# A change to a kernel

A Trainium2 kernel in raw Bass. Each change is traced through the code before it is run; then its result is given, and at the end why.

## The inputs

From the reference program:

~~~python
D_MODEL = 1024
BATCH = 1
SEQ = 2048
DEPTH = 2
GRID_W = 64
CTX_LEN = 256
HEAD_DIM = 64
N_Q_HEADS = 12
N_KV_HEADS = 4
Q_PER_KV = N_Q_HEADS // N_KV_HEADS
ATTN_W = N_Q_HEADS * HEAD_DIM
KV_W = N_KV_HEADS * HEAD_DIM
ROPE_THETA = 10000.0
ROPE_PAIRS = HEAD_DIM // 4
Q_BLOCK = 128
N_FGROUPS = 4
FGROUP_W = 64
FNET_W = N_FGROUPS * FGROUP_W
EVEN_MIX_W = ATTN_W + FNET_W
EVEN_IN_W = 2 * ATTN_W + 2 * KV_W + 2 * FNET_W
EVEN_SPLITS = [ATTN_W, 2 * ATTN_W, 2 * ATTN_W + KV_W, 2 * ATTN_W + 2 * KV_W, 2 * ATTN_W + 2 * KV_W + FNET_W]
MLSTM_HEADS = 4
MLSTM_HEAD_DIM = 256
MLSTM_W = MLSTM_HEADS * MLSTM_HEAD_DIM
CHUNK = 128
N_GATES = 4 * MLSTM_HEADS
ODD_IN_W = 5 * MLSTM_W + N_GATES
ODD_SPLITS = [MLSTM_W, 2 * MLSTM_W, 3 * MLSTM_W, 4 * MLSTM_W, 5 * MLSTM_W]
N_EVEN = (DEPTH + 1) // 2
N_ODD = DEPTH // 2
ALPHA = (2.0 * DEPTH) ** 0.25
BETA = (8.0 * DEPTH) ** -0.25
EPS = 1e-6
kernel_name = 'hybrid_gqa_fnet_mlstm_prefix_dit'
_drawn_inputs = setup_inputs
def setup_inputs(seed: int = 0) -> dict:
    key = jax.random.key(seed)
    ks = jax.random.split(key, 17)
    nrm = lambda k, shape, std: jax.random.normal(k, shape, jnp.float32) * std
    lin = jnp.linspace(3.0, 6.0, MLSTM_HEADS, dtype=jnp.float32)
    zer = jnp.zeros((MLSTM_HEADS,), jnp.float32)
    gate_base = jnp.concatenate([zer, lin, zer, lin])
    return {
        'x': nrm(ks[0], (BATCH, SEQ, D_MODEL), 1.0),
        'c': nrm(ks[1], (BATCH, D_MODEL), 1.0),
        'ctx': nrm(ks[2], (BATCH, CTX_LEN, D_MODEL), 1.0),
        'c_ctx': nrm(ks[3], (D_MODEL,), 1.0),
        'ada_w': nrm(ks[4], (DEPTH, D_MODEL, 3 * D_MODEL), 0.5 * D_MODEL ** -0.5),
        'ada_b': nrm(ks[5], (DEPTH, 3 * D_MODEL), 0.02),
        'post_ln_gain': 1.0 + nrm(ks[6], (DEPTH, D_MODEL), 0.02),
        'post_ln_bias': nrm(ks[7], (DEPTH, D_MODEL), 0.02),
        'even_w_in': nrm(ks[8], (N_EVEN, D_MODEL, EVEN_IN_W), D_MODEL ** -0.5),
        'even_q_gain': 1.0 + nrm(ks[9], (N_EVEN, HEAD_DIM), 0.02),
        'even_k_gain': 1.0 + nrm(ks[10], (N_EVEN, HEAD_DIM), 0.02),
        'even_f_gain': 1.0 + nrm(ks[11], (N_EVEN, N_FGROUPS, FGROUP_W), 0.02),
        'even_w_fmix': nrm(ks[12], (N_EVEN, N_FGROUPS, FGROUP_W, FGROUP_W), FGROUP_W ** -0.5),
        'even_w_out': nrm(ks[13], (N_EVEN, EVEN_MIX_W, D_MODEL), BETA * EVEN_MIX_W ** -0.5),
        'odd_w_in': nrm(ks[14], (N_ODD, D_MODEL, ODD_IN_W), D_MODEL ** -0.5),
        'odd_gate_bias': gate_base + nrm(ks[15], (N_ODD, N_GATES), 0.1),
        'odd_w_out': nrm(ks[16], (N_ODD, MLSTM_W, D_MODEL), BETA * MLSTM_W ** -0.5),
    }
def setup_inputs(seed=0):
    import zlib
    import numpy as np
    out = dict(_drawn_inputs(seed))
    spreads = {}
    factors = {'even_q_gain': 8.0, 'even_k_gain': 8.0, 'even_f_gain': 21.807}
    for name, (base, spread) in spreads.items():
        noise = np.random.default_rng([zlib.crc32(name.encode()), seed]).standard_normal(out[name].shape)
        drawn = base * np.exp(spread * noise) if base else spread * noise
        out[name] = __import__('jax').numpy.asarray(drawn.astype(out[name].dtype))
    for name, factor in factors.items():
        out[name] = (out[name] * factor).astype(out[name].dtype)
    return out
~~~

## The kernel

This version passes the check below. Parts that the changes do not touch are left out, as marked.

~~~python
from contextlib import ExitStack
import numpy as np
import concourse.bass as bass
from concourse import mybir
F32 = mybir.dt.float32
F32R = mybir.dt.float32r
ALU = mybir.AluOpType
ACT = mybir.ActivationFunctionType
AX = mybir.AxisListType
P = 128
D = 1024
KD = D // P
SEQ, CTX = 2048, 256
T = SEQ + CTX
NT = T // P
# ... lines 16 to 19 left out
NQ, NKV = 12, 4
# ... lines 21 to 25 left out
CH = 512
# ... lines 27 to 33 left out
VW = HD
class Memory:
# ... lines 36 to 39 left out
    def ps(self, name, shape=(P, 512)):
        return self.stack.enter_context(self.nc.psum_tensor(name, list(shape), F32))
# ... lines 42 to 64 left out
def modulation(nc, m, a, s, keep):
# ... lines 66 to 73 left out
    pcol = m.ps("mod_pcol")
    prow = [m.ps(f"mod_prow{i}") for i in range(2)]
# ... lines 76 to 92 left out
    with nc.Block() as block:
# ... lines 94 to 135 left out
        def _(pe):
            pe.wait_ge(rows_done, 2)
            nr = 0
            for n in range(2 * NCH):
                l, c = n // NCH, n % NCH
                pe.wait_ge(w_ld[n % 2], 16 * (n // 2 + 1))
                if c < 4:
                    if l == 1 and c == 0:
                        pe.wait_ge(col_done, 1)
                    for j in range(4):
                        t = 4 * c + j
                        for k in range(KD):
                            mm = nc.tensor.matmul(pcol[:, 2 * t:2 * t + 2], wbuf[:, n % 2, k, j * P:(j + 1) * P], sil[:, k, :],
                                                  start=(k == 0), stop=(k == KD - 1))
                    mm.then_inc(col_mm, 1)
                else:
                    for src in range(2 - l):
                        if nr >= 2:
                            pe.wait_ge(row_done, nr - 1)
                        for k in range(KD):
                            mm = nc.tensor.matmul(prow[nr % 2][:], sil_row[:, src, k, :], wbuf[:, n % 2, k, :], start=(k == 0), stop=(k == KD - 1))
                        mm.then_inc(row_mm, 1)
# ... lines 158 to 163 left out
def projections(nc, m, a, s, keep, layer):
# ... lines 165 to 168 left out
    GATED = (3, 6)[layer]
    NAR = CH if L0 else CH // 2
# ... lines 171 to 174 left out
    K, RING, NST, NACC, PIECES, NX = len(steps), 2, 3, 3, 2, 3
# ... lines 176 to 183 left out
    x = m.sb(tag + "x", [P, NX, D])
    stats, mv, rstd = m.sb(tag + "stats", [P, 2, 2, 6]), m.sb(tag + "mv", [P, 2, 2]), m.sb(tag + "rstd", [P, 2, 1])
    half, eps, warm = m.sb(tag + "half", [P, 1]), m.sb(tag + "eps", [P, 1]), m.sb(tag + "warm", [P, 1])
    tp = [m.ps(tag + f"tp{i}", (P, 2, 512)) for i in range(2)]
    acc = [m.ps(tag + f"acc{i}") for i in range(NACC)]
    if not L0:
# ... lines 190 to 192 left out
        gacc = m.ps(tag + "gacc")
# ... lines 194 to 198 left out
    x_ld, stats_done, var_done, rstd_done, xn_done = m.sem(tag + "x_ld", NX), m.sem(tag + "stats_d"), m.sem(tag + "var"), m.sem(tag + "rstd_d"), m.sem(tag + "xn")
    ready, tr_done, hf_dve, hf_act = m.sem(tag + "ready"), m.sem(tag + "tr"), m.sem(tag + "hf_dve"), m.sem(tag + "hf_act")
    w_ld, w_hi, w_lo = m.sem(tag + "w_ld"), m.sem(tag + "w_hi"), m.sem(tag + "w_lo")
    hi_done, lo_done, mm_done = m.sem(tag + "hi"), m.sem(tag + "lo"), m.sem(tag + "mm")
# ... lines 203 to 218 left out
    with nc.Block() as block:
        @block.sync
        def _(sp):
            def load_x(n):
                if n >= NX:
                    sp.wait_ge(tr_done, n - NX + 1)
                sp.dma_start(x[:, n % NX, :], x_src[n * P:(n + 1) * P, :]).then_inc(x_ld[n % NX], 16)
            for n in range(NX):
                load_x(n)
            for k, (c, t) in enumerate(steps):
                if c == 0 and t == 0:
                    load_x(NX)
# ... lines 231 to 236 left out
                at, width = (c * CH, CH) if L0 or c < GATED else (GATED * CH + (c - GATED) * NAR, NAR)
                sp.dma_start(out[t * P:(t + 1) * P, at:at + width], stage[:, k % NST, 0:width]).then_inc(stored[k % NST], 16)
# ... lines 239 to 244 left out
        def _(act):
# ... lines 246 to 297 left out
            for k, (c, t) in enumerate(steps):
# ... lines 299 to 303 left out
                if by_act[k]:
# ... lines 305 to 307 left out
                    nc.scalar.activation(stage[:, k % NST, :], acc[k % NACC][:], ACT.Silu if c else ACT.Copy).then_inc(out_act, 1)
# ... lines 309 to 313 left out
                elif c >= GATED:
                    act.wait_ge(mm_done, k + 1)
                    evicted(act, k - 1)
                    nc.scalar.activation(sg[:], acc[k % NACC][:], ACT.Sigmoid).then_inc(sg_done, 1)
# ... lines 318 to 353 left out
        def _(dve):
            V = nc.vector
            def statistics(n):
                p = n % 2
                dve.wait_ge(x_ld[n % NX], 16 * (n // NX) + 16)
                if n >= 2:
                    dve.wait_ge(rstd_done, n - 1)
                for h in range(2):
                    V.bn_stats(stats[:, p, h, :], x[:, n % NX, h * 512:(h + 1) * 512]).then_inc(stats_done, 1)
# ... lines 363 to 366 left out
            def normalise(n):
                p = n % 2
                dve.wait_ge(rstd_done, n + 1)
                V.tensor_scalar(x[:, n % NX, :], x[:, n % NX, :], mv[:, p, 0:1], rstd[:, p, :], ALU.subtract, ALU.mult).then_inc(xn_done, 1)
# ... lines 371 to 383 left out
            def out_of_psum(k):
# ... lines 385 to 391 left out
                if c < GATED:
                    V.tensor_copy(st, acc[k % NACC][:]).then_inc(out_done, 1)
                else:
                    i = k - first_of[GATED]
                    dve.wait_ge(sg_done, i + 1)
                    V.tensor_tensor(st[:, NAR:], acc[k % NACC][:, NAR:], sg[:, NAR:], ALU.mult).then_inc(sgz_done, 1)
# ... lines 398 to 422 left out
        def _(pe):
            def turned(n):
# ... lines 425 to 428 left out
                for k in range(KD):
                    tr = nc.tensor.transpose(tp[n % 2][:, k // 4, (k % 4) * P:(k % 4 + 1) * P], x[:, n % NX, k * P:(k + 1) * P], keep["ident"][:])
# ... lines 431 to 433 left out
            for k, (c, t) in enumerate(steps):
# ... lines 435 to 440 left out
                for i in range(KD):
                    if k == first_of[c] and i % KP == 0:
                        piece_low(pe, PIECES * c + i // KP)
                    mm = split_mm(nc, acc[k % NACC][:], h_hi[:, r, i, :], h_lo[:, r, i, :], whi[:, c % 2, i, :], wlo[:, c % 2, i, :], i == 0, i == KD - 1)
                mm.then_inc(mm_done, 1)
                if not L0 and c == 0:
# ... lines 447 to 450 left out
                    for i in range(KD):
                        mm = split_mm(nc, gacc[:, 0:P], wg_hi[:, i, :], wg_lo[:, i, :], h_hi[:, r, i, :], h_lo[:, r, i, :], i == 0, i == KD - 1)
                    mm.then_inc(g_mm, 1)
# ... lines 454 to 457 left out
def over_turns(eng, count, before, body, after=None):
# ... lines 459 to 473 left out
def heads(nc, m, a, s, keep, kres, vres):
    NHD, NU, NR_RAW = NQ + NKV, FW // HD, 3
    NS = NHD + NU
# ... lines 477 to 480 left out
    sq = m.sb("hd_sq", [P, NS, HD])
    ss, root, near, rs = m.sb("hd_ss", [P, NS]), m.sb("hd_root", [P, NS]), m.sb("hd_near", [P, NS]), m.sb("hd_rs", [P, 2, NS])
# ... lines 483 to 491 left out
    tp = [m.ps(f"hd_tp{i}") for i in range(NGR)]
# ... lines 493 to 500 left out
    with nc.Block() as block:
# ... lines 502 to 524 left out
        def _(act):
# ... lines 526 to 539 left out
            def out_of_psum(n):
                p = n % 2
                for g in range(NGR):
# ... lines 543 to 546 left out
                    dst = qt[:, p, 4 * g:4 * g + 4, :] if g < 3 else kres[:, 4 * (g - 3):4 * (g - 3) + 4, n * P:(n + 1) * P]
# ... lines 548 to 569 left out
        def _(pool):
# ... lines 571 to 580 left out
            for n in range(NT):
# ... lines 582 to 586 left out
                for i, (lo, hi) in enumerate(SPLIT):
                    x2 = raw[:, n % NR_RAW, lo * HD:hi * HD].rearrange("p (h d) -> p h d", d=HD)[:, :, 32:64]
                    nc.gpsimd.tensor_tensor(px2[:, :, lo:hi, :], x2.unsqueeze(1).broadcast_to([P, 2, hi - lo, 32]),
                                            table[:, p, :, 2 * i + 1, :].unsqueeze(2).broadcast_to([P, 2, hi - lo, 32]), ALU.mult).then_inc(px2_done, 1)
# ... lines 591 to 609 left out
        def _(dve):
# ... lines 611 to 618 left out
            V.tensor_scalar(gf[:], gf[:], 2.0 * float(HD) ** 0.5, None, ALU.mult).then_inc(g_done, 1)
            def low_part(n):
                p = n % 2
                dve.wait_ge(hi_done, 2 * n + 2)
                V.tensor_tensor(parts[:, p, 0:NQ, HD:P], rot[:, p, 0:NQ, :], parts[:, p, 0:NQ, 0:HD].bitcast(F32), ALU.subtract).then_inc(lo_done, 1)
                V.tensor_tensor(parts[:, p, NHD:, 0:HD], rot[:, p, NQ:NHD, :], parts[:, p, NQ:NHD, 0:HD].bitcast(F32), ALU.subtract).then_inc(lo_done, 1)
            for n in range(NT):
                p = n % 2
                dve.wait_ge(table_done, n + 1)
                if n:
                    dve.wait_ge(r1_done, n)
                    dve.wait_ge(r2_done, n)
                for i, (lo, hi) in enumerate(SPLIT):
                    x1 = raw[:, n % NR_RAW, lo * HD:hi * HD].rearrange("p (h d) -> p h d", d=HD)[:, :, 0:32]
                    V.tensor_tensor(px1[:, :, lo:hi, :], x1.unsqueeze(1).broadcast_to([P, 2, hi - lo, 32]),
                                    table[:, p, :, 2 * i, :].unsqueeze(2).broadcast_to([P, 2, hi - lo, 32]), ALU.mult).then_inc(px1_done, 1)
                dve.wait_ge(sq_done, 2 * n + 2)
                if n:
                    dve.wait_ge(root_done, n)
                    dve.wait_ge(near_done, 3 * n)
                V.tensor_reduce(ss[:], sq[:], AX.X, ALU.add).then_inc(ss_done, 1)
                if n:
                    low_part(n - 1)
                dve.wait_ge(root_done, n + 1)
                if n >= 2:
                    dve.wait_ge(rot_done, n - 1)
                    dve.wait_ge(un_half, n - 1)
                V.reciprocal(near[:], root[:]).then_inc(near_done, 1)
                dve.wait_ge(near_done, 3 * n + 1)
                V.scalar_tensor_tensor(near[:], ss[:], HD * EPS, near[:], ALU.add, ALU.mult).then_inc(near_done, 1)
                dve.wait_ge(near_done, 3 * n + 2)
                V.tensor_tensor(near[:], near[:], root[:], ALU.add).then_inc(near_done, 1)
                dve.wait_ge(near_done, 3 * n + 3)
                V.reciprocal(rs[:, p], near[:]).then_inc(rs_done, 1)
                dve.wait_ge(px1_done, 2 * n + 2)
                dve.wait_ge(px2_done, 2 * n + 2)
                if n:
                    dve.wait_ge(rot_done, n)
                V.tensor_tensor(turn[:, :, 0:32], px1[:, 0], px2[:, 1], ALU.subtract).then_inc(r1_done, 1)
                dve.wait_ge(r1_done, n + 1)
                dve.wait_ge(r2_done, n + 1)
                dve.wait_ge(rs_done, n + 1)
                if n >= 2:
                    dve.wait_ge(lo_done, 2 * n - 2)
                V.tensor_tensor(rot[:, p], turn[:], rs[:, p, 0:NHD].unsqueeze(2).broadcast_to([P, NHD, HD]), ALU.mult).then_inc(rot_done, 1)
            low_part(NT - 1)
        @block.tensor
        def _(pe):
            pe.wait_ge(fixed_done, 3)
            for n in range(NT):
                p = n % 2
                pe.wait_ge(lo_done, 2 * n + 2)
                for g in range(NGR):
                    if n:
                        pe.wait_ge(tr_out[g], n)
                    for i in range(4):
                        tr = nc.tensor.transpose(tp[g][:, i * P:(i + 1) * P], parts[:, p, 4 * g + i, :].bitcast(F32), keep["ident"][:])
                    tr.then_inc(tr_done[g], 1)
def attention(nc, m, a, s, keep, kres, vres, tag, q0, nq, nb, nk):
    W = nq * P
    NP, NB = nk // 2, QPK * nb
    LAT = NP > 1
    TOTAL = NKV * NB
    RING, QB = 6, 2 if LAT else TOTAL
    U = 3 if LAT else 1
    C = NP // U
    spans = [(x, min(512, nk * P - x)) for x in range(0, nk * P, 512)]
    NS = len(spans)
    NX = nq * NS
    AHEAD = (2, 2, 2, 2, 2, 2, 2, 2, 0) if LAT else (0,)
    EXTRA = 2
    IN_DVE, IN_POOL = (0, 1, 3), (2, 5, 4, 6, 7, 8)
    qa, qb = m.sb(tag + "qa", [P, QB, W], F32R), m.sb(tag + "qb", [P, QB, W], F32R)
    qx = m.sb(tag + "qx", [P, QB, W], F32R) if LAT else qa
    e = m.sb(tag + "e", [P, RING, 2, W])
    mx = m.sb(tag + "mx", [P, NX])
    negm = m.sb(tag + "negm", [P, QB, nq], F32R)
    acc_d, acc_p = m.sb(tag + "acc_d", [P, 2, W]), m.sb(tag + "acc_p", [P, 2, W])
    asum, ot = m.sb(tag + "asum", [P, 2, W]), m.sb(tag + "ot", [P, 2, W])
    rden = m.sb(tag + "rden", [P, nq])
# ... lines 699 to 706 stand in the diff
    st_mm, e_done, pv_mm = m.sem(tag + "st_mm"), m.sem(tag + "e"), m.sem(tag + "pv_mm")
    add_d, add_p, comb_done, asum_done = (m.sem(tag + x) for x in ("add_d", "add_p", "comb", "asum"))
    ot_done, fold_mm, rden_done, o_done = (m.sem(tag + x) for x in ("ot", "fold_mm", "rden", "o"))
    stored = m.sem(tag + "stored", 2)
    fixed = lambda n: isinstance(n, int)
    def over_blocks(eng, body):
        if not LAT:
            for n in range(TOTAL):
                body(n // NB, n, n, n, (n + 1) // NB)
            return
        V = NB // 2
        for g in range(NKV):
            lead = 2 if g == 0 else 1
            for x in range(2 * lead):
                body(g, NB * g + x, x % 2, V * g + x // 2, g)
            with eng.Fori(lead, V - 1) as v:
                for p in range(2):
                    body(g, v * 2 + (NB * g + p), p, v + V * g, g)
            for p in range(2):
                n = NB * g + NB - 2 + p
                body(g, n, p, n // 2, g + p if n < TOTAL - 1 else None)
    use = lambda n, v: (v if LAT else 0)
    pair = lambda p, j: (NP * p + j) % RING
    prev_p = lambda p, back: (p - back) % 2 if LAT else p - back
    with nc.Block() as block:
        @block.sync
        def _(sp):
            sp.dma_start(fold[:], a["fold"]).then_inc(fold_ld, 16)
            def load_x(n, p):
                h = n // nb
                cols = bass.ds((q0 + (n % nb) * nq) * P, W)
                sp.dma_start(qx[:, p, :].bitcast(F32), s["q"][bass.ds(h, 1), :, cols].rearrange("h p n -> p (h n)")).then_inc(x_ld[p], 16)
            def load(n, p):
                h = n // nb
                cols = bass.ds((q0 + (n % nb) * nq) * P, W)
                sp.dma_start(qa[:, p, :].bitcast(F32), s["q"][bass.ds(h, 1), :, cols].rearrange("h p n -> p (h n)")).then_inc(q_ld[p], 16)
                sp.dma_start(qb[0:HD, p, :].bitcast(F32), s["q"][bass.ds(h, 1), 0:HD, cols].rearrange("h p n -> p (h n)")).then_inc(q_ld[p], 16)
            def row(n, p):
                sp.wait_ge(negm_done, n + 1)
                if fixed(n) and n == 0:
                    sp.wait_ge(zero_done, 1)
                for i in range(nq):
                    sp.dma_start(qb[HD:HD + 1, p, i * P:(i + 1) * P].bitcast(F32), negm[:, p, i:i + 1].bitcast(F32)).then_inc(row_ld[p], 16)
            def store(n, p):
                sp.wait_ge(o_done, n + 1)
                h = n // nb
                rows = bass.ds((q0 + (n % nb) * nq) * P, W)
                sp.dma_start(s["attn"][rows, bass.ds(h * HD, HD)].rearrange("(t p) d -> p t d", p=P), o[:, p % 2]).then_inc(stored[p % 2], 16)
            for n in range(QB):
                if LAT:
                    load_x(n, n)
                load(n, n)
            row(0, 0)
            if not LAT:
                for n in range(1, TOTAL):
                    row(n, n)
            def body(g, n, p, v, nxt):
                more = LAT and not (fixed(n) and n + 2 >= TOTAL)
                if more:
                    sp.wait_ge(sx_mm, (n + 1) * NX)
                    load_x(n + 2, p)
                if LAT and nxt is not None:
                    row(n + 1, 1 - p)
                if not (fixed(n) and n == 0):
                    store(n - 1, prev_p(p, 1))
                if more:
                    sp.wait_ge(st_mm, (n + 1) * NP)
                    load(n + 2, p)
            over_blocks(sp, body)
            store(TOTAL - 1, TOTAL - 1)
            for i in range(2):
                sp.wait_ge(stored[i], 16 * (TOTAL // 2))
        @block.scalar
        def _(act):
            def weights(n, p, j):
                k = n * NP + j
                act.wait_ge(st_mm, k + 1)
                if not (fixed(k) and k < RING):
                    act.wait_ge(pv_mm, k - RING + 1)
                    if not LAT:
                        act.wait_ge(asum_done, k - RING + 1)
                    else:
                        old, b = (j - RING, n) if j >= RING else (j + NP - RING, n - 1)
                        if old in IN_DVE:
                            act.wait_ge(add_d, b * 2 + max(IN_DVE.index(old), 1))
                        else:
                            act.wait_ge(add_p, b * 5 + max(IN_POOL.index(old), 1))
                nc.scalar.activation(e[:, pair(p, j), :, :], st[(NP * p + j) % 2][:, :, 0:W], ACT.Exp).then_inc(e_done, 1)
            def out(n, p):
                act.wait_ge(pv_mm, (n + 1) * NP)
                if not (fixed(n) and n < 2):
                    act.wait_ge(fold_mm, n - 1)
                nc.scalar.activation(ot[:, p % 2, :], acc[:, 0:W], ACT.Copy).then_inc(ot_done, 1)
            def body(g, n, p, v, nxt):
                if not (fixed(n) and n == 0):
                    out(n - 1, prev_p(p, 1))
                for j in range(NP):
                    weights(n, p, j)
            over_blocks(act, body)
            out(TOTAL - 1, TOTAL - 1)
        @block.gpsimd
        def _(pool):
            nc.gpsimd.memset(ones[:], 1.0).then_inc(ones_done, 1)
            def sums(n, p):
                pool.wait_ge(e_done, n * NP + 6)
                if not (fixed(n) and n == 0):
                    pool.wait_ge(asum_done, n)
                nc.gpsimd.tensor_tensor(acc_p[:], e[:, pair(p, 2)], e[:, pair(p, 5)], ALU.add).then_inc(add_p, 1)
                for i, j in enumerate(IN_POOL[2:]):
                    pool.wait_ge(e_done, n * NP + j + 1)
                    pool.wait_ge(add_p, n * 5 + i + 1)
                    nc.gpsimd.tensor_tensor(acc_p[:], acc_p[:], e[:, pair(p, j)], ALU.add).then_inc(add_p, 1)
                pool.wait_ge(add_d, n * 2 + 2)
                pool.wait_ge(add_p, n * 5 + 5)
                nc.gpsimd.tensor_tensor(acc_p[:], acc_p[:], acc_d[:], ALU.add).then_inc(comb_done, 1)
                pool.wait_ge(comb_done, n + 1)
                if not (fixed(n) and n < 2):
                    pool.wait_ge(fold_mm, n - 1)
                nc.gpsimd.tensor_tensor(asum[:, p % 2, :], acc_p[:, 0, :], acc_p[:, 1, :], ALU.add).then_inc(asum_done, 1)
            def body(g, n, p, v, nxt):
                if LAT:
                    sums(n, p)
            if LAT:
                over_blocks(pool, body)
        @block.vector
        def _(dve):
            V = nc.vector
            V.memset(qb[HD:P].bitcast(F32), 0.0).then_inc(zero_done, 1)
            def maxima(n, p, x):
# ... lines 836 to 842 stand in the diff
                    dve.wait_ge(row_ld[p], v * (16 * nq))
                V.tensor_reduce(negm[:, p, :], mx[:].rearrange("p (s c) -> p s c", s=nq), AX.X, ALU.max, negate=True).then_inc(negm_done, 1)
            def add(n, p, i):
                dve.wait_ge(e_done, n * NP + IN_DVE[i + 1] + 1)
                if i == 0:
                    if not (fixed(n) and n == 0):
                        dve.wait_ge(comb_done, n)
                    V.tensor_tensor(acc_d[:], e[:, pair(p, 0)], e[:, pair(p, 1)], ALU.add).then_inc(add_d, 1)
                else:
                    dve.wait_ge(add_d, n * 2 + i)
                    V.tensor_tensor(acc_d[:], acc_d[:], e[:, pair(p, IN_DVE[i + 1])], ALU.add).then_inc(add_d, 1)
            def norm(n, p, v):
                dve.wait_ge(fold_mm, n + 1)
                V.reciprocal(rden[:], fo[:, 0:nq * (HD + 1)].rearrange("p (s d) -> p s d", s=nq)[:, :, HD]).then_inc(rden_done, 1)
                dve.wait_ge(rden_done, n + 1)
                if not (fixed(n) and n < 2):
                    dve.wait_ge(stored[p % 2], v * 16)
                V.tensor_tensor(o[:, p % 2], fo[:, 0:nq * (HD + 1)].rearrange("p (s d) -> p s d", s=nq)[:, :, 0:HD],
                                rden[:].unsqueeze(2).broadcast_to([P, nq, HD]), ALU.mult).then_inc(o_done, 1)
            def body(g, n, p, v, nxt):
                started = not (fixed(n) and n == 0)
                if not LAT:
                    dve.wait_ge(e_done, n + 1)
                    if n >= 2:
                        dve.wait_ge(fold_mm, n - 1)
                    V.tensor_tensor(asum[:, p % 2, :], e[:, pair(p, 0), 0, :], e[:, pair(p, 0), 1, :], ALU.add).then_inc(asum_done, 1)
                    if started:
                        norm(n - 1, p - 1, (n - 1) // 2)
                    return
                x = 0
                def some(count):
                    nonlocal x
                    if nxt is not None:
                        for i in range(x, x + count):
                            maxima(n + 1, 1 - p, i)
                        x += count
                for j in range(NP):
                    if j and j % C == 0:
                        some(EXTRA)
                        add(n, p, j // C - 1)
                    some(AHEAD[j])
                    if j == 7 and nxt is not None:
                        bias(n + 1, 1 - p, v + p)
                    if j == 8 and started:
                        norm(n - 1, 1 - p, v - 1 + p)
            for n in range(1 if LAT else TOTAL):
                for x in range(NX):
                    maxima(n, n, x)
                bias(n, n, 0)
            over_blocks(dve, body)
            norm(TOTAL - 1, TOTAL - 1, (TOTAL - 1) // 2)
        @block.tensor
        def _(pe):
            mm = nc.tensor.matmul
# ... lines 897 to 907 stand in the diff
                    pe.wait_ge(q_ld[p], (v + 1) * 32 if LAT else 32)
                    pe.wait_ge(row_ld[p], (v + 1) * (16 * nq) if LAT else 16 * nq)
                if not (fixed(k) and k < 2):
                    pe.wait_ge(e_done, k - 1)
                dst = st[(NP * p + j) % 2]
                for t in range(2):
                    keys = slice((2 * j + t) * P, (2 * j + t + 1) * P)
                    mm(dst[:, t, 0:W], kres[:, g, keys], qa[:, p, :], start=True, stop=False)
                    y = mm(dst[:, t, 0:W], kres[:, NKV + g, keys], qb[:, p, :], start=False, stop=True)
                y.then_inc(st_mm, 1)
            def values(g, n, p, j):
                pe.wait_ge(e_done, n * NP + j + 1)
                if j == 0 and not (fixed(n) and n == 0):
                    pe.wait_ge(ot_done, n)
                for t in range(2):
                    y = mm(acc[t * HD:(t + 1) * HD, 0:W], vres[:, 2 * j + t, g, :], e[:, pair(p, j), t, :], start=(j == 0), stop=(j == NP - 1))
                y.then_inc(pv_mm, 1)
            def folded(n, p):
                pe.wait_ge(ot_done, n + 1)
# ... lines 927 to 932 stand in the diff
                    y = mm(fo[:, at + HD:at + HD + 1], asum[:, p % 2, cols], ones[:], start=True, stop=True)
                y.then_inc(fold_mm, 1)
            def body(g, n, p, v, nxt):
                started = not (fixed(n) and n == 0)
                last_g = (n - 1) // NB if fixed(n) else g
                if not LAT:
                    scores(g, n, p, 0, 0)
                    if started:
                        values(last_g, n - 1, p - 1, 0)
                    if n >= 2:
                        folded(n - 2, p - 2)
                    return
                x = 0
                def some(count):
                    nonlocal x
                    if nxt is not None:
                        for i in range(x, x + count):
                            high_scores(n + 1, 1 - p, v + p, nxt, i)
                        x += count
                for j in range(NP):
                    if j == 0 and started:
                        for i in range(NP - C, NP):
                            values(last_g, n - 1, 1 - p, i)
                    if j and j % C == 0:
                        some(EXTRA)
                        for i in range(j - C, j):
                            values(g, n, p, i)
                    some(AHEAD[j])
                    scores(g, n, p, v, j)
                    if j == 7 and started:
                        folded(n - 1, 1 - p)
            pe.wait_ge(fold_ld, 16)
            pe.wait_ge(ones_done, 1)
            for n in range(1 if LAT else TOTAL):
                for x in range(NX):
                    high_scores(n, n, 0, n // NB, x)
            over_blocks(pe, body)
            n = TOTAL - 1
            if LAT:
                for j in range(NP - C, NP):
                    values(NKV - 1, n, 1, j)
                folded(n, 1)
            else:
                values(NKV - 1, n, n, 0)
                folded(n - 1, n - 1)
                folded(n, n)
class OutWeights:
    def __init__(self, nc, m, layer, w):
        tag = f"ow{layer}_"
        self.nc, self.w, self.tag = nc, w, tag
        self.whi, self.wlo = m.sb(tag + "whi", [P, KD, D], F32R), m.sb(tag + "wlo", [P, KD, D], F32R)
        self.wst = m.sb(tag + "wst", [P, D])
    def signals(self, m):
        self.ld, self.hi, self.lo = (m.sem(self.tag + x) for x in ("ld", "hi", "lo"))
    def load(self, eng, k):
        eng.wait_ge(self.lo, k)
        eng.dma_start(self.wst[:], self.w[bass.ds(k * P, P), :]).then_inc(self.ld, 16)
    def high_part(self, act, k):
        act.wait_ge(self.ld, k * 16 + 16)
        self.nc.scalar.activation(self.whi[:, k, :], self.wst[:], ACT.Copy).then_inc(self.hi, 1)
    def low_part(self, pool, k):
        pool.wait_ge(self.hi, k + 1)
        self.nc.gpsimd.tensor_tensor(self.wlo[:, k, :], self.wst[:], self.whi[:, k, :].bitcast(F32), ALU.subtract).then_inc(self.lo, 1)
def fourier(nc, m, a, s, keep, out_weights):
    jobs = ((0, CT, "dft_ctx"), (CT, LT, "dft_lat"))
    H = LT // 2
    u = m.sb("fo_u", [P, NT, FW])
    ev, od = m.sb("fo_ev", [P, H - 1, FW]), m.sb("fo_od", [P, H - 1, FW])
    z = m.sb("fo_z", [P, H + 1 + 2, 3, FW])
    tabs = [m.sb("fo_" + name, [P, 2, R, P]) for _, R, name in jobs]
    head_tab, mix = m.sb("fo_head", [P, 2, P]), m.sb("fo_mix", [P, 2, P])
    g12 = m.sb("fo_g", [P, 2, 2, P])
    yt = m.sb("fo_yt", [P, 2, 4, P])
    o = m.sb("fo_o", [P, 2, FW])
    pg, py, po = m.ps("fo_pg"), [m.ps(f"fo_py{i}") for i in range(2)], [m.ps(f"fo_po{i}") for i in range(2)]
    ld, chain, z_done = m.sem("fo_ld"), m.sem("fo_chain"), m.sem("fo_z_done")
    g_mm, g_done = m.sem("fo_g_mm"), m.sem("fo_g_done")
    y_mm, y_out, o_mm, o_out, stored = m.sem("fo_y_mm"), m.sem("fo_y_out"), m.sem("fo_o_mm"), m.sem("fo_o_out"), m.sem("fo_stored", 2)
    out_weights.signals(m)
    outs = [(j, R, r, (H + 1 + r if j == 0 else min(r, R - r)), j == 1 and r > H) for j, (_, R, _) in enumerate(jobs) for r in range(R)]
    with nc.Block() as block:
# ... lines 1014 to 1074 left out
        def _(pe):
            pe.wait_ge(ld, 80)
            for c in range(2):
                for h in range(2):
                    mm = nc.tensor.matmul(pg[:, (2 * c + h) * P:(2 * c + h + 1) * P], head_tab[:, c, :], mix[:, h, :], start=True, stop=True)
            mm.then_inc(g_mm, 1)
            pe.wait_ge(z_done, 1)
            def mixed(n):
# ... lines 1083 to 1087 left out
                for h in range(2):
                    for c in range(2):
                        mm = nc.tensor.matmul(po[n % 2][:, h * P:(h + 1) * P], yt[:, n % 2, 2 * h + c, :], g12[:, c, h, :], start=(c == 0), stop=(c == 1))
                mm.then_inc(o_mm, 1)
            for n, (j, R, r, slot, conj) in enumerate(outs):
# ... lines 1093 to 1098 left out
                for h in range(2):
                    cols = slice(h * P, (h + 1) * P)
                    for c, terms in enumerate((((re, co), (im, si)), ((re, si), (nim, co)))):
# ... lines 1102 to 1104 left out
                        for i, (lhs, rhs) in enumerate(terms):
                            mm = nc.tensor.matmul(dst, lhs[:, cols], rhs, start=(i == 0), stop=(i == len(terms) - 1))
                mm.then_inc(y_mm, 1)
# ... lines 1108 to 1110 left out
def mixer_out(nc, m, a, s, keep, layer, out, out_weights):
# ... lines 1112 to 1128 left out
    tp, acc = [m.ps(tag + f"tp{i}", (P, 2, 512)) for i in range(2)], [m.ps(tag + f"acc{i}", (P, 2, 512)) for i in range(2)]
    const = m.sem(tag + "const")
    in_ld, x_ld, y_done, x_used = m.sem(tag + "in_ld", 2), m.sem(tag + "x_ld", 2), m.sem(tag + "y_done", 2), m.sem(tag + "x_used", 2)
    tr_done, hi_done, lo_done = m.sem(tag + "tr"), m.sem(tag + "hi"), m.sem(tag + "lo")
    mm_done, chain, var_done, rstd_done = m.sem(tag + "mm"), m.sem(tag + "chain"), m.sem(tag + "var"), m.sem(tag + "rstd_d")
# ... lines 1134 to 1136 left out
    with nc.Block() as block:
# ... lines 1138 to 1206 left out
        def _(dve):
            dve.wait_ge(const, 16 * (4 if L0 else 3))
            K = 3
            def post(n, p, v):
# ... lines 1211 to 1214 left out
                nc.vector.tensor_tensor(r[:], acc[p][:].rearrange("p a n -> p (a n)"), gate[:, kind, :], ALU.mult).then_inc(acc_out, 1)
# ... lines 1216 to 1229 left out
                assert c.n == K
# ... lines 1231 to 1250 left out
        def _(pe):
            def products(n, p):
# ... lines 1253 to 1255 left out
                for h in range(2):
                    for k in range(KD):
                        mm = split_mm(nc, acc[p][:, h, :], y_hi[:, p, k, :], y_lo[:, p, k, :], whi[:, k, h * CH:(h + 1) * CH], wlo[:, k, h * CH:(h + 1) * CH], k == 0, k == KD - 1)
                mm.then_inc(mm_done, 1)
# ... lines 1260 to 1271 left out
def gate_rows(nc, m, a, s, keep, mrow, cols, dec):
    R = NR
# ... lines 1274 to 1281 left out
    tp = [m.ps(f"gr_tp{i}") for i in range(2)]
    pd = m.ps("gr_pd")
# ... lines 1284 to 1290 left out
    with nc.Block() as block:
# ... lines 1292 to 1363 left out
        def _(pe):
# ... lines 1365 to 1377 left out
            for r in range(2 * MH):
                mm = nc.tensor.matmul(pd[:, r * NT:(r + 1) * NT], sel[:, r, :], decr[:], start=True, stop=True)
            mm.then_inc(d_mm, 1)
def mlstm(nc, m, a, s, keep, mrow, cols, dec, out_weights):
# ... lines 1382 to 1395 left out
    tp = [m.ps(f"ml_tp{i}") for i in range(2)]
    psc, pmx, pin, pst = m.ps("ml_psc"), m.ps("ml_pmx"), m.ps("ml_pin"), m.ps("ml_pst")
    pup = m.ps("ml_pup", (P, 2, 512))
    const, ready = m.sem("ml_const"), m.sem("ml_ready")
    ld = [[m.sem(f"ml_ld{d}{p}") for p in range(2)] for d in range(2)]
    col_done, tr_done, tr_out, sc_mm, mx_mm = (m.sem("ml_" + x) for x in ("col", "tr", "tr_out", "sc", "mx"))
# ... lines 1402 to 1405 left out
    NU = len(U)
    TURNS = LT // 2
    assert TURNS == KD
# ... lines 1409 to 1411 left out
    with nc.Block() as block:
# ... lines 1413 to 1544 left out
        def _(pe):
            mm = nc.tensor.matmul
            def update(u, base):
# ... lines 1548 to 1550 left out
                for k in range(2):
                    x = mm(pup[:, k, 0:VC], kb[:, d, p, hh * MD + k * P:hh * MD + (k + 1) * P], vw[:, u % 2, :], start=True, stop=True)
# ... lines 1553 to 1556 left out
            with pe.Fori(0, TURNS) as v:
# ... lines 1558 to 1565 left out
                def scores(u):
# ... lines 1567 to 1569 left out
                    for k in range(2):
                        x = mm(psc[:, 0:P], qkt[:, u % 2, 2 + k, :], qkt[:, u % 2, k, :], start=(k == 0), stop=(k == 1))
                    x.then_inc(sc_mm, 1)
                    pe.wait_ge(dw_done, b + u)
                    mm(pmx[:, 0:P], sel[:, d * MH + hh, :], mrow[:, bass.ds(chunk(v, p, d) * P, P)], start=True, stop=False)
                    mm(pmx[:, 0:P], keep["ident"][:], mask[:, d, :], start=False, stop=True).then_inc(mx_mm, 1)
                def outputs(u):
# ... lines 1577 to 1579 left out
                    mm(pin[:, 0:VC], sw[:, u % 2, :], vb[:, d, p, hh, :], start=True, stop=True).then_inc(in_mm, 1)
                    pe.wait_ge(inter_done, b + u)
                    pe.wait_ge(up_done, b + NU + max(u - 2 * MH + 1, 0) if u >= 2 * MH else b + u + 2 * MH + 1)
                    for k in range(2):
                        x = mm(pst[:, 0:VC], qkt[:, u % 2, k, :], state[:, d, hh, k, :], start=(k == 0), stop=(k == 1))
# ... lines 1585 to 1625 left out
def tables():
# ... lines 1627 to 1636 left out
    for name, length in (("dft_lat", SEQ), ("dft_ctx", CTX)):
        R = length // P
        p, r, mm = np.arange(P)[:, None, None], np.arange(R)[None, :, None], np.arange(P)[None, None, :]
        ang = 2 * np.pi * ((p * (R * mm + r)) % length) / length
# ... lines 1641 to 1652 left out
def program(nc, a, out):
# ... lines 1654 to 1678 left out
    kres, vres = m.sb("kres", [P, 2 * NKV, T], F32R), m.sb("vres", [P, NT, NKV, VW])
    attention_stack, m.stack = m.stack, ExitStack()
    heads(nc, m, a, s, keep, kres, vres)
    m.end()
    attention(nc, m, a, s, keep, kres, vres, "ac_", 0, CT, 1, CT)
    m.end()
    attention(nc, m, a, s, keep, kres, vres, "al_", CT, 4, LT // 4, NT)
# ... lines 1686 to 1717 left out
~~~

## The check

Each version is built for the chip and then run in the instruction-level simulator with its race detector on. The run must end, and the outputs must be finite and agree with the reference within bounds. A version can fail by a data race, a semaphore race, a deadlock, NaN or inf, wrong values, a read of memory that it has not written, or a refusal by the build. The simulator fills memory that was never written with NaN and refuses most reads of bytes that still belong to an earlier tile.

## Change 1, to the kernel above

~~~diff
--- before.py
+++ after.py
@@ -699,8 +699,11 @@
     o = m.sb(tag + "o", [P, 2, nq, HD])
     fold, ones = m.sb(tag + "fold", [P, P]), m.sb(tag + "ones", [P, 1])
     st = [m.ps(tag + f"st{i}", (P, 2, 512)) for i in range(2)]
-    sx = [m.ps(tag + f"sx{i}") for i in range(2)]
-    acc, fo = m.ps(tag + "acc"), m.ps(tag + "fo")
+    slots = [m.ps(tag + f"sx{i}") for i in range(3)]
+    acc = m.ps(tag + "acc")
+    fo = slots[2]
+    NSX = 3 if LAT else 2
+    assert not LAT or (NX + 1) % NSX == 0 and NX % NSX == 2
     fold_ld, ones_done, zero_done = m.sem(tag + "fold_ld"), m.sem(tag + "ones"), m.sem(tag + "zero")
     x_ld, q_ld, row_ld = (m.sem(tag + x, QB) for x in ("x_ld", "q_ld", "row_ld"))
     sx_mm, sx_max, negm_done = m.sem(tag + "sx_mm"), m.sem(tag + "sx_max"), m.sem(tag + "negm")
@@ -836,7 +839,7 @@
                 dve.wait_ge(sx_mm, n * NX + x + 1)
                 if x == 0 and not (fixed(n) and n == 0):
                     dve.wait_ge(negm_done, n)
-                V.tensor_reduce(mx[:, x:x + 1], sx[(NX * p + x) % 2][:, 0:spans[x % NS][1]], AX.X, ALU.max).then_inc(sx_max, 1)
+                V.tensor_reduce(mx[:, x:x + 1], slots[x % NSX][:, 0:spans[x % NS][1]], AX.X, ALU.max).then_inc(sx_max, 1)
             def bias(n, p, v):
                 dve.wait_ge(sx_max, (n + 1) * NX)
                 if not (fixed(n) and n < QB):
@@ -897,11 +900,13 @@
             def high_scores(n, p, v, g, x):
                 if x == 0:
                     pe.wait_ge(x_ld[p], (v + 1) * 16) if LAT else pe.wait_ge(q_ld[p], 32)
-                if not (fixed(n) and n == 0 and x < 2):
-                    pe.wait_ge(sx_max, n * NX + x - 1)
+                if not (fixed(n) and n == 0 and x < NSX):
+                    pe.wait_ge(sx_max, n * NX + (min(x - 1, 0) if LAT and x < NSX else x + 1 - NSX))
+                if LAT and x == 2 and not (fixed(n) and n < 3):
+                    pe.wait_ge(o_done, n - 2)
                 lo, width = spans[x % NS]
                 i = x // NS
-                mm(sx[(NX * p + x) % 2][:, 0:width], qx[:, p, i * P:(i + 1) * P], kres[:, g, lo:lo + width], start=True, stop=True).then_inc(sx_mm, 1)
+                mm(slots[x % NSX][:, 0:width], qx[:, p, i * P:(i + 1) * P], kres[:, g, lo:lo + width], start=True, stop=True).then_inc(sx_mm, 1)
             def scores(g, n, p, v, j):
                 k = n * NP + j
                 if j == 0:
@@ -927,6 +932,8 @@
                 pe.wait_ge(asum_done, n + 1)
                 if not (fixed(n) and n == 0):
                     pe.wait_ge(o_done, n)
+                if LAT:
+                    pe.wait_ge(sx_max, TOTAL * NX if fixed(n) and n + 2 >= TOTAL else n * NX + (2 * NX + 18))
                 for i in range(nq):
                     at, cols = i * (HD + 1), slice(i * P, (i + 1) * P)
                     mm(fo[:, at:at + HD], ot[:, p % 2, cols], fold[:, 0:HD], start=True, stop=True)
~~~

### Trace

**Step 1. The diff by hunk.**
- Hunk 1: `sx` (two banks) and the separate `fo` become `slots` (three banks), with `fo = slots[2]`. `NSX` is 3 for LAT, else 2, and an assert is added.
- Hunk 2: `maxima` reads `slots[x % NSX]`.
- Hunk 3: `high_scores` gets a new `sx_max` threshold, a wait on `o_done` at x == 2, and destination `slots[x % NSX]`.
- Hunk 4: `folded` gets a LAT-only wait on `sx_max` before writing `fo`.

**Step 2. Constants, banks and the assert.** The latent call has nq=4, nb=4, nk=18. So NP=9, NB=12, TOTAL=48, W=512, C=3, V=6. The spans over 2304 columns are four of 512 and one of 256, so NS=5 and NX=20. The assert checks 21 % 3 == 0 and 20 % 3 == 2, and both hold. The context call has nq=2, nk=2, so NP=1, NS=1, NX=2, TOTAL=12, and its assert is short-circuited. PSUM use is `st` 2×2 banks + 3 slots + `acc` = 8 banks, as many as before. `fo` needs 4·65 = 260 columns of 512, so it fits a slot.

**Step 3. The context path.** The slot is x % 2, and the old index (2p+x) % 2 gives the same. The old threshold n·2+x−1 equals the new x+1−2. `fo` is slots[2], never reached by x % 2, and the new waits are behind `LAT`. This path is unchanged.

**Step 4. Do the writer and reader agree on the slot for LAT?** `mm(slots[x % NSX]...)` for block n bumps `sx_mm` to 20n+x+1. `maxima` waits for exactly `n * NX + x + 1` and reads `slots[x % NSX]`. Neither depends on p any more, and both are called with the same x. Slot 0 takes x=0,3,…,18; slot 1 takes 1,4,…,19; slot 2 takes 2,5,…,17.

**Step 5. Is a slot overwritten before its maximum is read?**
- x ≥ 3: the wait is `sx_max` ≥ 20n+x−2. The previous user x−3 brings the count to 20n+x−2. Exact.
- x = 0: min(−1,0) gives 20n−1. The previous user of slot 0 is x=18 of block n−1, count 20(n−1)+19 = 20n−1. Exact.
- x = 1: 20n, and the previous user is x=19 with count 20n. Exact.
- x = 2: min(1,0)=0 gives 20n, and the last score user is x=17 with count 20n−2. Covered.
- n = 0, x < 3: skipped, nothing earlier in those banks within this call. At x=3 the wait is 1.

The increments come from one engine, each attached to its own `tensor_reduce`, and the Vector queue is strict FIFO by the Trainium skill's PSUM page. A count therefore names one prefix of reads.

**Step 6. Where does the fold fall among the slot 2 writes?** On PE, body n issues high scores of block n+1 as: j=0: 0,1; j=1: 2,3; j=2: 4,5; j=3: 6,7 then 8,9; j=4: 10,11; j=5: 12,13; j=6: 14,15 then 16,17; j=7: 18,19. This totals 20. `folded(n-1)` follows at j=7. The last slot 2 score before it is x=17 of block n+1, whose read leaves `sx_max` at 20(n+1)+18. With m=n−1 the new wait is 20m+58 = 20(n+1)+18. Exact.

First trip: body 1 folds 0 and waits 58; block 2 x=17 gives 2·20+18=58. Middle: body 20 folds 19 and waits 438; block 21 gives 438. Body 46 folds 45 and waits 958 of 960. Body 47 folds 46 with no scores in that body, since `nxt` is None; m+2=48 selects TOTAL·NX = 960, reached in body 46. Fold 47 waits 960 too. Inside `Fori` the largest folded block is 44, so the uncapped branch never exceeds the total.

**Step 7. Can the next slot 2 score destroy `fo` before `norm` reads it?** `folded(n-1)` in body n is followed by `high_scores(n+2, ..., 2)` in body n+1 at j=1. It waits `o_done` ≥ (n+2)−2 = n. `norm(n-1)` makes the n-th `o_done`, on the final `tensor_tensor` that reads `fo`; the reciprocal's read is covered by `rden_done`. So block 3 waits 1 in body 2, after fold 0 in body 1. Blocks 1 and 2 are skipped: no fold precedes block 1 x=2 (body 0) or block 2 x=2 (body 1, where fold 0 comes later at j=7). In between, PE writes only slots 0 and 1, `st` and `acc`, which are other banks. The PSUM page's bank rule is met.

**Step 8. Is there a cycle through the new waits?** In DVE body n the reads 16,17 come at j=6, then 18,19 and `bias` at j=7, then `norm(n-1)` at j=8. The fold's `sx_max` wait needs DVE past read 17, before `norm`. Earlier DVE waits are `add(n,p,1)` on `e_done` 9n+4, needing score 3, already issued by PE, and `comb_done` ≥ n for add 0. The latter needs pool's sums of n−1, whose last `e_done` is 9n. None needs fold n−1. `negm_done` is DVE's own, from the previous body.

The wait on `o_done` n in body n+1 needs `norm(n-1)`, whose `fold_mm` comes from PE body n, already past. Its `stored` wait needs store(n−3), which the sync queue issues in body n−2 after `row(n-1)`, itself needing `negm_done` n from DVE body n−2. DVE also passes `bias` first; its `row_ld` count is of block n−1, from sync body n−2. PE waiting at x=2 has already issued x=0 and 1, and DVE owes `norm(n-1)` before touching block n+2. The suspected loop does not close.

**Step 9. Start and tail.** The prologue computes block 0 with both engines interleaved by `sx_max`; depth 3 is only looser. At the tail, `folded(47)` waits `o_done` 47, from `norm(46)` in DVE body 47 at j=8, which needs fold 46 and not fold 47. `norm(47)` follows. The thresholds are reachable.

**Step 10. Accumulation and operands.** Each score and fold matmul into the shared bank has `start=True, stop=True`, so nothing accumulates over bits left by another group. Widths stay ≤ 512. The two fold matmuls per i use disjoint columns and are complete groups, so a later `start` clearing bits harms nothing. `norm` reads only the 260 columns just written, and `maxima` reads only its own span, even for the 256-wide one.

**Step 11. Loop expressions.** `n * NX + (2 * NX + 18)`, `n - 2` and the −1 offset are of the same affine form as waits already present. `min` acts only on Python integers, because x is static. Lines 843 onward for `bias` keep totals of 20(n+1), unchanged.

**Step 12. Weighing.** The riskiest access is the score into `slots[2]` at x=2 over the fold result. `pe.wait_ge(o_done, n - 2)` closes it, and the opposite direction is closed by the wait for 20n+58. No fault was found in counts, banks or ordering, so the version is expected to pass.

Verdict before the run: it passes the check (chance of passing: 93 in 100).

### Result

The version passed the check. It also gave the right result on a Trainium2 chip.

## Why change 1 passed

A near version failed with a data race:

~~~text
PsumBankConflict: PSUM bank conflict (core 0): PE WRITE(al_sx0) and the earlier DVE READ(al_sx0) both use PSUM bank 4, partitions 0-31, and nothing orders them: the earlier instruction is DVE instruction #588 and engine PE is only synchronized with DVE instructions through #587.
Prior Instruction I-10569 : DVE TensorReduce wait:S[al_sx_mm]>=19 out=[dt.float32@al_mx_set+18:[[20, 128], [1, 1]]] in=[dt.float32@al_sx0_set:[[512, 128], [1, 512]]] op=AluOpType.max axis=AxisListType.X  update:S[al_sx_max]++1
[cut]
~~~

From that version to this one:

~~~diff
--- before.py
+++ after.py
@@ -902,5 +902,5 @@
                     pe.wait_ge(x_ld[p], (v + 1) * 16) if LAT else pe.wait_ge(q_ld[p], 32)
                 if not (fixed(n) and n == 0 and x < NSX):
-                    pe.wait_ge(sx_max, n * NX + x + 1 - NSX if x < 2 or x >= NSX or not LAT else n * NX)
+                    pe.wait_ge(sx_max, n * NX + (min(x - 1, 0) if LAT and x < NSX else x + 1 - NSX))
                 if LAT and x == 2 and not (fixed(n) and n < 3):
                     pe.wait_ge(o_done, n - 2)
~~~

Three slots break the modular spacing at a block boundary. NX is 20 and the slot is `x % NSX`, so slot 0's last score in a block is x=18 and slot 1's is x=19. The next writers are x=0 and x=1 of the following block, only two scores later instead of three.

The line that keeps this right is `n * NX + (min(x - 1, 0) if LAT and x < NSX else x + 1 - NSX)`. It gives 20n−1 for x=0 and 20n for x=1 and x=2, exactly the counts after reads 18 and 19.

The near version used `n * NX + x + 1 - NSX` for x < 2, which gives 20n−2 and 20n−1, each one short. At n=1, x=0 it waited for 18. The message names a DVE read with `S[al_sx_mm]>=19` and output `al_mx_set+18`, which is x=18 of block 0, on `al_sx0`. PE was synchronized only through instruction #587, and that read is #588. The x=1 shortfall was not named by the message.

The deciding rule comes from the message and the PSUM page: PE may not write a bank and quadrant while DVE reads it unless something orders them.

The shared bank `slots[2]` holds too. `pe.wait_ge(o_done, n - 2)` precedes the score at x=2. The wait for 20n+58 in `folded`, capped at 960, precedes the fold.

The trace in hindsight. The forecast was right. Step 5 decided it: it recomputed the x=0 and x=1 thresholds as 20n−1 and 20n against previous readers x=18 and x=19, the very pair that the near version missed. Steps 6 and 7 closed the fold's sharing of slot 2; their figures 58, 438, 958 and 960 recount correctly. The passing run settles step 8's doubt about a wait cycle and step 9's doubt about the tail in the simulator. The separate chip run gave the right result. Step 2 used `CT`, `LT`, `QPK` and `HD`, whose definitions stand in left-out lines; their values follow from the reference program's constants. No other step took a value from left-out lines.

To carry over. When a ring of PSUM banks grows to a depth that does not divide the number of uses per block and its index restarts each block, recompute the reuse threshold for the first uses of a block from the last user of each bank, not from the ring depth.
